# A change to a kernel

A Trainium2 kernel in Tile. Each change is traced through the code before it is run; then its result is given, and at the end why.

## The inputs

From the reference program:

~~~python
D_MODEL = 2048
BATCH = 1
SEQ = 512
DEPTH = 1
HG_HEADS = 8
HG_DK = 128
HG_DV = 128
HG_WIDTH = HG_HEADS * HG_DK
HG_CHUNK = 64
AT_HEADS = 16
AT_KV_HEADS = 4
AT_HEAD_DIM = 64
AT_GROUP = AT_HEADS // AT_KV_HEADS
AT_WIDTH = AT_HEADS * AT_HEAD_DIM
KV_WIDTH = AT_KV_HEADS * AT_HEAD_DIM
WINDOW = 128
BLOCK = 128
N_BUCKETS = 32
MAX_EXACT = N_BUCKETS // 2
MAX_DISTANCE = 128
D_FF = 4 * D_MODEL
N_BRANCH = 2
EPS = 1e-6
NEG_INF = -1e30
IN_WIDTH = 4 * HG_WIDTH + AT_WIDTH + 2 * KV_WIDTH + N_BRANCH * D_MODEL
IN_OFFSETS = (
    HG_WIDTH,
    2 * HG_WIDTH,
    3 * HG_WIDTH,
    4 * HG_WIDTH,
    4 * HG_WIDTH + AT_WIDTH,
    4 * HG_WIDTH + AT_WIDTH + KV_WIDTH,
    4 * HG_WIDTH + AT_WIDTH + 2 * KV_WIDTH,
    4 * HG_WIDTH + AT_WIDTH + 2 * KV_WIDTH + D_MODEL,
)
kernel_name = "hgrn2_swa_sink_gated_hybrid_block"
_first_inputs = setup_inputs
_narrow_inputs = setup_inputs
~~~

The reference program's inputs, by name, type and shape:

~~~text
x: float32 [1, 512, 2048]
c: float32 [1, 2048]
w_ada: float32 [1, 2048, 12288]
b_ada: float32 [1, 12288]
norm1_g: float32 [1, 2048]
norm2_g: float32 [1, 2048]
w_in: float32 [1, 2048, 9728]
hg_lb_logits: float32 [2, 1024]
hg_out_norm_g: float32 [1, 128]
q_norm_g: float32 [1, 64]
k_norm_g: float32 [1, 64]
attn_sinks: float32 [1, 16]
rel_bias_table: float32 [32, 16]
w_branch_hg: float32 [1, 1024, 2048]
w_branch_attn: float32 [1, 1024, 2048]
w_out: float32 [1, 2048, 2048]
w_ff1: float32 [1, 2048, 8192]
w_ff2: float32 [1, 8192, 2048]
~~~

## The kernel

This version passes the check below. Parts that the changes do not touch are left out, as marked.

~~~python
import math
from contextlib import ExitStack
import numpy as np
import concourse.bass as bass
import concourse.tile as tile
from concourse import mybir
from concourse._compat import with_exitstack
F32 = mybir.dt.float32
F32R = mybir.dt.float32r
AF = mybir.ActivationFunctionType
ALU = mybir.AluOpType
AX = mybir.AxisListType
PSUM = bass.MemoryType.PSUM
P = 128
T = 512
D = 2048
KT = 16
NH = 8
EPS = 1e-6
G0 = 12
# ... lines 21 to 33 stand in the diff
WT = 7 * 2 * P
MLP = ("B", "S")
MID = ("O", "L")
class Plan:
    def __init__(self):
        self.clk = {"PE": 0.0, "DVE": 0.0, "ACT": 0.0}
        self.last = 0.0
        self.gens = []
        self.live = {}
    def op(self, eng, ns):
        now = self.clk["PE"]
        t = max(self.clk[eng], now if eng != "PE" else 0.0) + ns
        self.clk[eng] = t
        self.last = max(self.last, t + 200.0)
    def spawn(self, gen, rank=1):
        self.gens.append([rank, len(self.gens), 0.0, gen])
        self.gens.sort(key=lambda e: (e[0], e[1]))
    def drive(self, lag=2500.0):
        progress = True
        while progress:
            progress = False
            for e in list(self.gens):
                now = self.clk["PE"]
                if e[2] > now or max(self.clk["DVE"], self.clk["ACT"]) > now + (lag if e[0] < 9 else 1000.0):
                    continue
                self.last = now
                try:
                    r = next(e[3])
                    e[2] = now + 1.0 if r == "wait" else 0.0 if r == "go" else self.last + 600.0
                except StopIteration:
                    self.gens.remove(e)
                    r = None
                progress = progress or r != "wait"
                if r != "wait":
                    break
    def until(self, cond):
        n = 0
        while not cond():
            self.drive()
            if not cond():
                self.clk["PE"] += 200.0
# ... lines 75 to 82 stand in the diff
    fst = ctx.enter_context(tc.tile_pool(name="fst", bufs=1))
    act = ctx.enter_context(tc.tile_pool(name="act", bufs=1))
    cst = ctx.enter_context(tc.tile_pool(name="cst", bufs=1))
    tiny = ctx.enter_context(tc.tile_pool(name="tiny", bufs=1))
    psA = ctx.enter_context(tc.tile_pool(name="psA", bufs=NACC, space=PSUM))
    psM = ctx.enter_context(tc.tile_pool(name="psM", bufs=NMX, space=PSUM))
    dram = ctx.enter_context(tc.tile_pool(name="dram", bufs=1, space=bass.MemoryType.DRAM))
    cst.tile([P, FILL], F32, name="fill")
    late = ctx.enter_context(ExitStack())
    pools = {"mid": late.enter_context(tc.tile_pool(name="mid", bufs=1))}
    def home(tag):
        return pools["mlp"] if tag in MLP else pools["mid"] if tag in MID else act
    uid = [0]
    def nm(s):
        uid[0] += 1
        return f"{s}_{uid[0]}"
    def free_size(ap):
        n = 1
        for s in ap.shape[1:]:
            n *= s
        return n
    def tt(out, in0, in1, op):
        nc.vector.tensor_tensor(out=out, in0=in0, in1=in1, op=op)
        pl.op("DVE", free_size(out) * 1.04 + 70)
    def stt(out, in0, scalar, in1, op0, op1):
        nc.vector.scalar_tensor_tensor(out=out, in0=in0, scalar=scalar, in1=in1, op0=op0, op1=op1)
        pl.op("DVE", free_size(out) * 1.04 + 70)
# ... lines 110 to 119 left out
    SETS = {AF.Exp: 6, AF.Ln: 6, AF.Sigmoid: 2}
# ... lines 121 to 126 left out
    def sact(out, in_, func, **kw):
        need = SETS.get(func)
        c = free_size(out) * 0.833 + 100 + (93 if "accum_out" in kw else 0)
        if need is not None:
            act_set(need)
        nc.scalar.activation(out=out, in_=in_, func=func, **kw)
        pl.op("ACT", c)
# ... lines 134 to 139 left out
    def take(tag, shape=None, dt=F32, name=None):
        pl.live[tag] = pl.live.get(tag, 0) + 1
        return home(tag).tile(shape or [P, T], dt, tag=tag, bufs=BUFS[tag], name=nm(name or tag))
    def drop(tag, n=1):
        pl.live[tag] -= n
        assert pl.live[tag] >= 0, tag
    def room(tag, n=1):
        return pl.live.get(tag, 0) + n <= (NMX if tag == "mx" else BUFS[tag])
    def need(tag, n=1):
        while not room(tag, n):
            yield "wait"
    def mx():
        pl.live["mx"] = pl.live.get("mx", 0) + 1
        return psM.tile([P, T], F32, tag="mx", name=nm("mx"))
    def acc():
        return psA.tile([P, T], F32, tag="acc", name=nm("acc"))
    def small(n=4):
        return tiny.tile([P, n], F32, tag="s", bufs=8, name=nm("s"))
    def cload(name, shape, src, dt=F32):
# ... lines 159 to 165 left out
        SP.dma_start(out=t, in_=xT[:, kt, :])
# ... lines 167 to 207 left out
    def split(src, hi, lo):
        sact(hi, src, AF.Copy)
        tt(lo, src, hi.bitcast(F32), ALU.subtract)
    def mm3(ps, whi, wlo, x, first, last):
        mm(ps, whi, x[0], first, False)
        mm(ps, whi, x[1], False, False)
        mm(ps, wlo, x[0], False, last)
# ... lines 215 to 219 left out
        sact(w, ps, AF.Ln, bias=eps, scale=s)
        sact(y, w, AF.Exp, scale=-0.5)
# ... lines 222 to 225 left out
        for _ in gen:
            pass
    items = []
    loads = []
    def add_load(src, n):
        loads.append((src, n))
        return len(loads) - 1
    def add_item(ld, c0, w, emit, pre=None, post=None, prep=None):
        items.append((ld, c0, w, emit, pre, post, prep or split_plain))
    def wt():
        return act.tile([P, WT], F32R, tag="wt", bufs=BUFS["wt"], name=nm("wt"))
    def split_plain(raw):
        t = wt()
        hi, lo = t[:, 0:T], t[:, T:2 * T]
        split(raw, hi, lo)
        return hi, lo
    def add_tile(srcs, xs, post, pre=None):
        cell = {}
        nk = 8 * len(srcs)
        for hf, src in enumerate(srcs):
            ld = add_load(src, 1024)
            for q in range(2):
                k0 = hf * 8 + q * 4
                def emit(hi, lo, k0=k0):
                    x = xs(k0 + 4)
                    if k0 == 0:
                        cell["ps"] = acc()
                    for k in range(4):
                        mm3(cell["ps"], hi[:, k * P:(k + 1) * P], lo[:, k * P:(k + 1) * P], x[k0 + k], k0 + k == 0,
                            k0 + k == nk - 1)
                        if k == 1:
                            pl.drive()
                end = k0 + 4 == nk
                add_item(ld, q * T, T, emit, pre if k0 == 0 else None, (lambda: post(cell["ps"])) if end else None)
    def ready(tiles):
        def get(k):
            pl.until(lambda: len(tiles) >= k)
            return tiles
        return get
    def halves(w, n):
        return [w[n, :, 0:1024], w[n, :, 1024:2048]]
    ahead_of = {}
    doubled = set()
    todo = []
    state = {"load": 0, "split": 0, "item": 0}
    raws = {}
    wts = {}
    def pump_loads():
# ... lines 274 to 280 stand in the diff
                n -= 2 * P
                raw = raw[:, 0:n]
                full, src = src, src[:, 0:n]
# ... lines 284 to 290 stand in the diff
                            in_=full[:, None, 3 * c:4 * c].to_broadcast([P, 2, c]), accum_op=ALU.add)
                raw = (raw, s, tag)
            raws[state["load"]] = raw
            state["load"] += 1
    def pump_splits(upto):
        while state["split"] < min(upto + 1, len(items)):
            ld, c0, w, *_, prep = items[state["split"]]
            wts[state["split"]] = prep(raws[ld][:, c0:c0 + w]) if prep is split_plain else prep(*raws[ld])
            state["split"] += 1
    def step(ahead=AHEAD, drive=True):
        i = state["item"]
        state["item"] += 1
        pump_loads()
        pump_splits(i + ahead_of.get(i, ahead))
        pump_loads()
        _, _, _, emit, pre, post, _ = items[i]
        if pre:
            pre()
        emit(*wts.pop(i))
        if post:
            post()
        if todo:
            todo.pop(0)()
        if drive:
            pl.drive()
    def ada_step(a, raw, kt):
        if kt == 0:
            ts(a, raw, c_act[:, 0:1], ALU.mult)
        else:
            stt(a, raw, c_act[:, kt:kt + 1], a, ALU.mult, ALU.add)
# ... lines 321 to 323 left out
    def ada_acc():
        return pools["mid"].tile([P, T], F32, tag="aa", bufs=1, name=nm("aa"))
    def ada_rest():
        n = 0
        raw = []
        def fetch(n):
            while len(raw) < min(n + BUFS["ada"], 256):
                t = pools["mid"].tile([P, T], F32, tag="ada", bufs=BUFS["ada"], name=nm("ada"))
                SP.dma_start(out=t, in_=wada2[len(raw)])
                raw.append(t)
        fetch(0)
        for g in range(4):
            for q in range(4):
                cb = ada_acc()
                SP.dma_start(out=cb, in_=bass.AP(cd.tensor, cd.offset + T * q, [[0, P], [1, T]]))
                lead = state["item"] + 2
                while state["item"] < lead:
# ... lines 341 to 354 stand in the diff
                tt(t, t, adaq[:, :, q], ALU.add)
            tt(adaT[:, d], t, adaT[:, d], ALU.add)
            yield
    h = []
    ev = {}
    def evac_to(key, tag, func):
        def post(ps):
            pl.until(lambda: room(tag))
            t = take(tag)
            sact(t, ps, func)
            ev[key] = t
        return post
    def evac_silu(key, tag):
        def post(ps):
            pl.until(lambda: room(tag))
            t = take(tag)
            sact(t, ps, AF.Sigmoid)
            tt(t, ps, t, ALU.mult)
            ev[key] = t
        return post
# ... lines 375 to 377 left out
    def start_evac(i, j, ps):
        last = j == KT // 2 - 1
# ... lines 380 to 407 left out
    held = {}
    for j in range(KT // 2):
        for g in range(G0 // 2):
            if g % 2 == 0:
                ld = add_load(wg0[j, g // 2], 1024)
            def emit(hi, lo, j=j, g=g):
                for s in range(2):
                    i = 2 * g + s
                    if i not in HELD:
                        ps = mx()
                    elif j == 0:
                        ps = held[i] = acc() if i in HELD[:NACC] else mx()
                    else:
                        ps = held[i]
                    stop = i not in HELD or j == KT // 2 - 1
                    for k in range(2):
                        c = slice((2 * s + k) * P, (2 * s + k + 1) * P)
                        mm3(ps, hi[:, c], lo[:, c], h[2 * j + k], (i not in HELD or j == 0) and k == 0, stop and k == 1)
                    start_evac(i, j, ps)
            add_item(ld, (g % 2) * T, T, emit)
    n_start = len(items)
    widx = [0]
    def next_win():
        n = widx[0]
        widx[0] += 1
        return halves(win, n)
    hx = ready(h)
    for hd in range(NH):
        if hd == 2:
            for kk in akeys:
                add_tile(next_win(), hx, evac_to((1, kk), "O", AF.Copy))
        for kk in ("f", "q", "v", "g"):
# ... lines 440 to 442 left out
            if kk == "f":
                add_tile(next_win(), hx, evac_to(key, "C", AF.Sigmoid))
            elif kk == "v":
                add_tile(next_win(), hx, evac_to(key, "C", AF.Copy))
            else:
                add_tile(next_win(), hx, evac_silu(key, "C"))
    n_mix = len(items)
    m = {}
# ... lines 451 to 463 stand in the diff
            if br == 0:
                pl.until(lambda: room("C"))
                m[n] = take("C")
                tt(m[n], ps, s, ALU.mult)
            else:
# ... lines 469 to 474 stand in the diff
        return post
    def split_raw(src, dst):
        for t in src:
            yield from need("O", 2)
            hi, lo = take("O", dt=F32R), take("O", dt=F32R)
            split(t, hi, lo)
            drop("O")
            dst.append((hi, lo))
            yield
    def split_hg():
        yield from split_raw(ohg, xb[1])
    def split_m():
        for n in range(KT):
            while n not in msdone:
                yield "wait"
            hi, lo = take("A", dt=F32R), take("A", dt=F32R)
            split(m[n], hi, lo)
            drop("C")
# ... lines 493 to 512 stand in the diff
    def xload(n):
        def pre():
            xr[n] = take("T")
            SP.dma_start(out=xr[n], in_=xT[:, n, :])
        return pre
    def out_post(n):
        def post(ps):
            t = take("C")
            stt(t, ps, adaT[:, 32 + n:33 + n], xr.pop(n), ALU.mult, ALU.add)
            drop("T")
            x1.append(t)
            if n == 0:
                sqs["a"] = take("T")
                sact(sqs["a"], t, AF.Square)
            else:
                sq = take("T")
                sact(sq, t, AF.Square)
                tt(sqs["a"], sqs["a"], sq, ALU.add)
                drop("T")
            if n == KT - 2:
                pl.until(lambda: not pl.gens)
                late.close()
                pools["mlp"] = late.enter_context(tc.tile_pool(name="mlp", bufs=1))
                stt(G2, adaT[:, 64:80], 1.0, g2_sb, ALU.add, ALU.mult)
            if n == 4:
                act_set(6)
# ... lines 539 to 550 stand in the diff
            mm3(ps[:, c], hi[:, k * P:(k + 1) * P], lo[:, k * P:(k + 1) * P], part(mg[4 * q + k], c), q + k == 0,
                q + k == 6)
    def x1_half(c, ps):
        stt(x1[-1][:, c], ps[:, c], adaT[:, 47:48], sqs["x"][:, c], ALU.mult, ALU.add)
        sact(sqs["q"][:, c], x1[-1][:, c], AF.Square)
    def sum_half(c):
# ... lines 557 to 560 left out
    def make_h2(kt, c=slice(0, T)):
        scale_h2(kt, c)
        shift_h2(kt, c)
    def scale_h2(kt, c=slice(0, T)):
        if kt == len(h2):
            h2.append((take("A", dt=F32R), take("A", dt=F32R)))
# ... lines 567 to 570 left out
    def shift_h2(kt, c=slice(0, T)):
        hi, lo = part(h2[kt], c)
# ... lines 573 to 575 left out
        stt(lo, t[:, c], b, hi.bitcast(F32), ALU.add, ALU.subtract)
# ... lines 577 to 582 left out
    def last_emit(q):
        def emit(hi, lo):
            a, b = HALF
            i = state["item"]
            kept.append((hi, lo))
            pl.until(lambda: len(mg) >= 4 * q + 4)
            if q == 0:
                sqs["pa"], sqs["pb"] = acc(), acc()
            out_part(q, a, sqs["pa"])
            if q < 3:
                return
            sqs["q"] = take("T")
            x1_half(a, sqs["pa"])
            drop("A", 32)
            out_part(0, b, sqs["pb"])
            pump_splits(i)
            sum_half(a)
            sqs["r"], sqs["w"] = take("T"), take("T")
            norm_half(a)
            out_part(1, b, sqs["pb"])
            make_h2(0, a)
            pump_splits(i + 1)
            out_part(2, b, sqs["pb"])
            out_part(3, b, sqs["pb"])
            x1_half(b, sqs["pb"])
            drop("T")
            make_h2(1, a)
            kept.clear()
# ... lines 611 to 621 left out
    def first_emit(kt):
        def emit(hi, lo):
# ... lines 624 to 668 left out
    for kt in range(KT):
        if kt % 2 == 0:
            ld = add_load(wfg[kt // 2], 1024)
# ... lines 672 to 676 left out
    tb = {}
# ... lines 678 to 692 left out
        tb[j] = [x, y]
# ... lines 694 to 696 left out
        hi, lo = take("B", dt=F32R), take("B", dt=F32R)
# ... lines 698 to 701 left out
        tb[j] = [x, (z[:, 0, :], z[:, 1, :]), (hi[:, a], lo[:, a]), (hi[:, b], lo[:, b])]
    def t_last(j):
        a, b = HALF
        hi, lo = part(h2[2 * j], b)
        split(tb[j][0][:, a], hi, lo)
        drop("T")
        tb[j][0] = (hi, lo)
    def hidden(r, g):
        hi, lo = take("B", dt=F32R), take("B", dt=F32R)
        split(r, hi, lo)
        drop("T")
        a_t[g].append((hi, lo))
# ... lines 714 to 718 left out
    def ff1_post(g):
        def post(ps):
            hidden(relu2(ps), g)
        return post
    waiting = []
    def split_waiting(g):
        rs = list(waiting)
        waiting.clear()
        if rs:
            todo.append(lambda: [hidden(r, g) for r in rs])
    def ff2_post(g, n):
        def post(ps):
            stt(x1[n], ps, adaT[:, 80 + n:81 + n], x1[n], ALU.mult, ALU.add)
            if g == NG - 1:
                SP.dma_start(out=outT[n], in_=x1[n])
            if n == KT - 1:
# ... lines 735 to 797 stand in the diff
            sact(r0, r0, AF.Square)
            sact(r1[:, a], e2[:, 0, :], AF.Relu, scale=-1.0)
            sact(r1[:, b], e1[:, 1, :], AF.Relu, scale=-1.0)
# ... lines 801 to 816 stand in the diff
            while todo:
                todo.pop(0)()
        for n in range(KT):
            if n % 2 == 0:
                ld = add_load(wff2[g, n // 2], 1024)
            early = g == NG - 1 and n < 4
            def part2(n, ks):
                hi, lo, ps = kept2[n]
                for k in ks:
                    mm3(ps, hi[:, k * P:(k + 1) * P], lo[:, k * P:(k + 1) * P], a_t[g][k], k == 0, k == 3)
            def emit(hi, lo, n=n, early=early, part2=part2):
                kept2[n] = (hi, lo, mx() if n < 3 and not early or early and n == 3 else acc())
                if not early:
                    pl.until(lambda: len(a_t[g]) == GF)
                    part2(n, range(4))
                    return
                part2(n, range(2))
                if n == 0:
                    flush()
                if n == 3:
                    for m in range(4):
                        part2(m, range(2, 4))
            def post(n=n, early=early):
                for m in range(4) if early else (n,):
                    ff2_post(g, m)(kept2.pop(m)[2])
                    if m == 3 and early or m < 3 and not early:
                        drop("mx")
# ... lines 844 to 848 left out
    def tiles45(i):
        def post(ps):
            waiting.append(relu2(ps))
            if i == 1:
                rest = lambda: None
                todo.append(lambda: (t_last(0), t_last(1)))
                for j in range(2, KT // 2):
                    if j == 6:
                        todo.extend([rest] * (16 - len(todo)))
                    if j > 5:
                        todo.append(lambda j=j: (t_sums(j), t_split(j), t_last(j)))
                    else:
                        todo.extend([lambda j=j: (t_sums(j), t_split(j)), lambda j=j: t_last(j), rest])
# ... lines 862 to 893 left out
    def startup():
        nf = [0]
        raw = {}
# ... lines 897 to 903 left out
        ps = mx()
# ... lines 905 to 915 left out
        r1, w = take("T"), take("T")
# ... lines 917 to 922 left out
        cell = {}
# ... lines 924 to 949 left out
        def make_h(j):
# ... lines 951 to 956 left out
            for kt in (c0, c0 + 1):
# ... lines 958 to 963 left out
                else:
                    stt(t, t, s, r1, ALU.mult, ALU.mult)
                    sact(hi, t, AF.Identity, bias=b)
                    stt(lo, t, b, hi.bitcast(F32), ALU.add, ALU.subtract)
                drop("C")
                h.append((hi, lo))
# ... lines 970 to 978 left out
        for j in range(8):
            if j == 6:
                mask_load()
            for g in range(G0 // 2):
                step(2, drive=False)
                if j < 7:
                    for r in SCH[g]:
                        if r < 4:
                            ada_round(j + 1, r)
                        elif r == 4:
                            ada_end(j + 1)
                        else:
# ... lines 991 to 997 stand in the diff
        sq, y = take("L"), take("L")
        sact(sq, raw, AF.Square)
        yield
        p2 = mx()
        mm(p2, bones, sq)
# ... lines 1003 to 1005 left out
        stt(raw, raw, kg_sb, y, ALU.mult, ALU.mult)
        drop("L", 2)
    def q_rstd(tiles, out):
        yield from need("L", 4)
        yield from need("mx")
        p2 = mx()
        sqs4 = []
        for t in tiles:
            sqs4.append(take("L"))
# ... lines 1015 to 1019 left out
        drop("L", 4)
        yield
        yield from need("L")
        sq = take("L")
# ... lines 1024 to 1038 left out
        sact(y, y, AF.Exp, scale=-0.5)
# ... lines 1040 to 1045 left out
    def att_unit(c, n, i, st):
# ... lines 1047 to 1060 left out
        m22, es22 = (t.rearrange("q (a b) -> q a b", b=2) for t in (m4, es))
# ... lines 1062 to 1074 left out
        for j in range(4):
            L = ls[j // 2][:, j % 2, 0:w]
# ... lines 1077 to 1080 left out
        for j in range(4):
            L = ls[j // 2][:, j % 2, 0:w]
# ... lines 1083 to 1113 left out
    def attention(c):
        st = {}
        for kk in akeys:
            while (c, kk) not in ev:
                yield "wait"
# ... lines 1119 to 1128 left out
        def v_nat():
# ... lines 1130 to 1134 left out
            sact(vT.rearrange("p (n c) -> p n c", c=P), pst.rearrange("p (n c) -> p n c", c=P), AF.Copy)
            drop("mx")
        def part(g):
            yield from g
            fin.append(1)
        for g in (k_norm(kn), v_nat(), q_rstd(qn, rq)):
            pl.spawn(part(g), 2)
        while len(fin) < 3:
            yield "wait"
        vn = vT.rearrange("p (n c) -> p n c", c=P)
        yield from need("O", 4)
        o = [take("O") for _ in range(4)]
        oat.extend(o)
        st.update(q=qn, k=kn, vn=vn, rq=rq, bias=bias, o=o)
        st["done"] = 0
        def unit(n, i):
            yield from att_unit(c, n, i, st)
            st["done"] += 1
        for i in range(8):
            while st["done"] < i - 1:
                yield "wait"
            pl.spawn(unit(i // 2, i % 2), 2)
# ... lines 1157 to 1164 stand in the diff
        hgc["m"] = take("L", [P, P], mybir.dt.uint32)
        G.dma_start(out=hgc["m"], in_=mask_d)
    def hg_consts():
        vcopy(mask, hgc["m"])
        drop("L")
        hgc["rmask"] = take("C")
        nc.vector.memset(hgc["rmask"], 1.0)
        nc.vector.memset(hgc["rmask"].rearrange("p (n c) -> p n c", c=64)[:, :, 0:1], 0.0)
        hgc["smz"] = take("C", [P, 4, P])
        nc.vector.memset(hgc["smz"], 0.0)
        hgc["kez"] = take("C", [P, 8, 64])
# ... lines 1176 to 1179 left out
    def hgrn(hd):
        def wait(k):
            while (k, hd) not in ev:
                yield "wait"
        yield from wait("f")
        f = ev["f", hd]
        yield from need("C")
        yield from need("T")
        k, f2 = take("C"), take("T")
# ... lines 1189 to 1194 left out
        sact(f2, f2, AF.Ln, scale=2.0 ** 64)
# ... lines 1196 to 1204 left out
        b3 = chunks(b)
# ... lines 1206 to 1209 left out
        sact(bm, bm, AF.Exp, scale=-1.0)
        sact(bl, bl, AF.Exp, scale=-1.0)
        sact(b, b, AF.Exp)
        yield
        yield from wait("q")
        while hgc["kfree"] < hd:
            yield "wait"
# ... lines 1217 to 1240 left out
        while hgc["sfree"] < hd:
            yield "wait"
# ... lines 1243 to 1250 left out
        yield from wait("v")
# ... lines 1252 to 1306 left out
        sact(y, y, AF.Exp, scale=-0.5)
# ... lines 1308 to 1312 left out
        tt(sq, po, y[:, :, None].to_broadcast([P, 4, P]), ALU.mult)
        drop("mx")
        yield
        yield from need("mx")
# ... lines 1317 to 1320 left out
        yield from wait("g")
        yield from need("O")
        t = take("O")
        stt(t, po, hgg_sb, ev["g", hd], ALU.mult, ALU.mult)
        drop("mx")
        drop("C")
# ... lines 1327 to 1332 stand in the diff
    hg_consts()
    pl.spawn(attention(0), 2)
    for hd in range(NH):
# ... lines 1336 to 1345 stand in the diff
    a, b = _AQ + (8 * c + j) * 64, _AQ + (8 * c + 4 + j) * 64
    return list(range(a, a + 64)) + list(range(b, b + 64))
def _bucket(dist):
    n = np.maximum(dist, 0)
    nf = np.maximum(n, 1).astype(np.float32)
    large = 16 + (np.log(nf / np.float32(16)) / np.float32(math.log(8.0)) * np.float32(16)).astype(np.int32)
    return np.where(n < 16, n, np.minimum(large, 31))
def kernel(**inputs):
    import concourse.bacc as _bacc
    import concourse.tile as _tile
    from concourse.bass_utils import run_bass_kernel_spmd as _run
    I = {k: np.asarray(v) for k, v in inputs.items()}
    cc = np.ascontiguousarray
# ... lines 1359 to 1364 stand in the diff
    a1 = cc(w_ada[:, 0:4096].reshape(KT, P, 2, 8, 256).transpose(3, 0, 1, 2, 4).reshape(8, KT, P, 512))
    a2 = cc(w_ada[:, 4096:].reshape(KT, 4, 32, 4, 16, P).transpose(3, 1, 4, 5, 2, 0).reshape(256, P, T))
    w_in = I["w_in"][0]
    r = lambda a, n=P: list(range(a, a + n))
    att = [[r(_AK + 128 * c), r(_AV + 128 * c)] + [_aq_cols(c, j) for j in range(4)] for c in range(2)]
    tiles = list(att[0])
    for hd in range(NH):
        if hd == 2:
            tiles += att[1]
        tiles += [r(o + 128 * hd) for o in (_HF, _HQ, _HI, _HG)]
# ... lines 1375 to 1381 stand in the diff
            rows += [q - _AQ for q in _aq_cols(c, j)]
    wbat = kxn(I["w_branch_attn"][0][rows])
    wbhg = kxn(I["w_branch_hg"][0])
# ... lines 1385 to 1393 stand in the diff
    dist = u - 127
    valid = (dist >= 0) & (dist < 128)
    onehot = (np.arange(32)[:, None] == _bucket(np.where(valid, dist, 0))[None, :]).astype(np.float32)
    neg = np.where(valid, np.float32(0), np.float32(-1e30))[None, :].repeat(16, 0).astype(np.float32)
    s_i, c_i = np.arange(P)[:, None], np.arange(P)[None, :]
    mask = ((s_i // 64 == c_i // 64) & (s_i <= c_i)).astype(np.uint32)
    arrays = {
        "xT": cc(I["x"][0].T.reshape(KT, P, T).transpose(1, 0, 2)),
        "cT": chans(I["c"][0]),
# ... lines 1403 to 1409 stand in the diff
        "kgT": cc(np.tile(I["k_norm_g"][0], 2).reshape(P, 1)),
        "sinks": cc(I["attn_sinks"]),
        "table": cc(I["rel_bias_table"]),
        "ident": np.eye(P, dtype=np.float32),
        "mask": mask, "onehot": onehot, "neg": neg,
    }
    nc = _bacc.Bacc("TRN2", target_bir_lowering=False, num_devices=1, dynamic_dma_scratch_size=1024)
    args = [nc.dram_tensor(n, a.shape, mybir.dt.from_np(a.dtype), kind="ExternalInput").ap() for n, a in arrays.items()]
    args.append(nc.dram_tensor("outT", (KT, P, T), F32, kind="ExternalOutput").ap())
    with _tile.TileContext(nc) as tc:
        tile_block(tc, *args)
    r = _run(nc, [arrays], core_ids=[0])
    y = r.results[0]["outT"]
    return cc(np.asarray(y).reshape(D, T).T.reshape(1, T, D))
~~~

## The check

Each version is built for the chip and then run in the instruction-level simulator with its race detector on. The run must end, and the outputs must be finite and agree with the reference within bounds. A version can fail by a data race, a semaphore race, a deadlock, NaN or inf, wrong values, a read of memory that it has not written, or a refusal by the build. The simulator fills memory that was never written with NaN and refuses most reads of bytes that still belong to an earlier tile. Tile gives a tile its slot at its first write; tiles of one tag take their slots in the order in which the code first writes them, while other ready work may be reordered; a deadlock over slots is found when the kernel is built. The race detector takes semaphore waits and drains, with what follows from them, as order. Queue order serves between TensorE's matmuls and transposes, except in the row-tile case below; on another engine it does not order a compute instruction's write after an earlier compute instruction's read, whatever the distance. It also counts as data races, when nothing orders them, two engines on one PSUM bank and 32-partition quadrant, reads included; two matmuls from different row tiles of one tiling mode into one bank and quadrant; and two Pool instructions in which different Q7 cores both read or both write the same 16 partitions, the cores being counted from each operand's start partition. A wait on an engine's compute instruction covers its earlier compute instructions. Most reads of SBUF or PSUM bytes last written under another tensor's name are refused, padding included.

## Change 1, to the kernel above

~~~diff
--- before.py
+++ after.py
@@ -21,13 +21,13 @@
 HELD = (0, 2, 4, 8)
 GF = 4
 AHEAD = 2
-PACE = 1.35
+PACE = 1.0
 NACC = 3
 NMX = 5
 NADA = 12
 FIRST = ("ident", "adaT")
 FILL = 288
-SKEW = (1, 3)
+NCG = 8
 NDV = 4
 SCH = ((0,), (1,), (2, 3), (4, 5), (), ())
 BUFS = {"A": 32, "O": 25, "C": 16, "T": 6, "L": 5, "ada": 3, "raw": 3, "wt": 4, "B": 32, "S": 2}
@@ -75,8 +75,8 @@
             n += 1
             assert n < 5000, "stuck"
 @with_exitstack
-def tile_block(ctx, tc, xT, cT, wada1, wada2, badaT, g1T, g2T, wg0, win, wbat, wbhg, wout, wfg, wfp, wst,
-               wff2, lbT, hggT, qgT, kgT, sinks, table, ident_d, mask_d, onehot_d, neg_d, outT):
+def tile_block(ctx, tc, xT, cT, wada1, wada2, badaT, g1T, g2T, wg0, win, wgt, wbat, wbhg, wout, wfg, wfp,
+               wst, wff2, lbT, hggT, qgT, kgT, sinks, table, ident_d, mask_d, onehot_d, neg_d, outT):
     nc = tc.nc
     pl = Plan()
     PE, G, SP = nc.tensor, nc.gpsimd, nc.sync
@@ -274,7 +274,8 @@
         done = items[state["split"]][0] if state["split"] < len(items) else len(loads)
         while state["load"] < len(loads) and state["load"] < done + BUFS["raw"]:
             src, n = loads[state["load"]]
-            if state["load"] in doubled and not room("S") and not room("T", 5):
+            slot = "S" if "mlp" in pools else "L"
+            if state["load"] in doubled and not room(slot) and not room("T", 5):
                 return
             raw = act.tile([P, n], F32, tag="raw", bufs=BUFS["raw"], name=nm("raw"))
             if state["load"] in doubled:
@@ -284,7 +285,7 @@
             SP.dma_start(out=raw, in_=src)
             if state["load"] in doubled:
                 c = 2 * P
-                tag = "S" if room("S") else "T"
+                tag = slot if room(slot) else "T"
                 s = take(tag)
                 SP.dma_start(out=s, in_=src[:, 0:2 * c])
                 G.dma_start(out=s.rearrange("p (n c) -> p n c", c=c),
@@ -341,14 +342,14 @@
                     yield "wait"
                 for i in range(16):
                     fetch(n)
-                    while state["item"] < n_start + PACE * n or 0 < len(mg) < KT:
+                    while state["item"] < n_start + PACE * n:
                         yield "wait"
                     t = raw[n]
                     nc.vector.scalar_tensor_tensor(out=t, in0=t, scalar=1.0, in1=cb, op0=ALU.mult, op1=ALU.mult,
                                                    accum_out=adaq[:, i, q:q + 1])
                     pl.op("DVE", 680)
                     n += 1
-                    yield
+                    yield "go"
             d = slice(32 + 16 * g, 48 + 16 * g)
             t = adaq[:, :, 0]
             for q in range(1, 4):
@@ -451,13 +452,26 @@
     sig = {}
     xb = {0: [], 1: []}
     mg = []
+    sigd = {(br, n): dram.tile([P, T], F32, name=f"sig{br}_{n}") for br in range(2) for n in range(KT)}
     def gate_post(br, n):
         def post(ps):
             pl.until(lambda: room("T"))
             t = take("T")
             sact(t, ps, AF.Sigmoid)
-            sig[br, n] = t
+            def spill():
+                SP.dma_start(out=sigd[br, n], in_=t)
+                drop("T")
+            todo.append(spill)
         return post
+    def sig_load(k):
+        def pre():
+            for i in range(k, min(k + 3, 2 * KT)):
+                if i not in fetched and (i == k or room("T", 2)):
+                    fetched.add(i)
+                    t = sig[i // KT, i % KT] = take("T")
+                    SP.dma_start(out=t, in_=sigd[i // KT, i % KT])
+        return pre
+    fetched = set()
     def branch_post(br, n):
         def post(ps):
             s = sig.pop((br, n))
@@ -469,6 +483,8 @@
                 tt(s, ps, s, ALU.mult)
                 tt(m[n], m[n], s, ALU.add)
             drop("T")
+            if br == 1:
+                msdone[n] = True
             if (br, n) == (0, KT - 1):
                 drop("O", 16)
                 pl.spawn(split_hg(), 0)
@@ -493,20 +509,168 @@
             mg.append((hi, lo))
             yield
     msdone = {}
-    def gates_done(ps):
-        gate_post(1, KT - 1)(ps)
+    HALF = [slice(0, T // 2), slice(T // 2, T)]
+    hb = {}
+    hbdone = set()
+    att_done = []
+    def part(xs, c):
+        return xs[0][:, c], xs[1][:, c]
+    def full(xs):
+        t = take("T")
+        tt(t, xs[0].bitcast(F32), xs[1].bitcast(F32), ALU.add)
+        return t
+    def two(tag):
+        z = take(tag, [P, 2, T // 2], F32R)
+        return z[:, 0, :], z[:, 1, :]
+    def h_blocks():
+        a, b = HALF
+        while len(att_done) < 2:
+            yield "wait"
+        homes = ["O"] * 9 + ["L"] * 3 + ["C"] * 15
+        for j in range(KT // 2):
+            own = j < 3
+            tags = [homes.pop(0) for _ in range(4 if own else 3)]
+            while "C" in tags and len(ohg) < NH:
+                yield "wait"
+            for tag in set(tags):
+                yield from need(tag, tags.count(tag))
+            yield from need("T", 4)
+            e, o = full(h[2 * j]), full(h[2 * j + 1])
+            x, y = take("T"), take("T")
+            tt(x[:, a], e[:, b], e[:, a], ALU.subtract)
+            tt(x[:, b], x[:, a], o[:, b], ALU.subtract)
+            tt(y[:, a], e[:, b], o[:, b], ALU.subtract)
+            tt(y[:, b], o[:, b], o[:, a], ALU.subtract)
+            tt(y[:, b], y[:, b], x[:, a], ALU.subtract)
+            drop("T", 2)
+            yield
+            hi, lo = take(tags[0], dt=F32R), take(tags[1], dt=F32R)
+            split(y, hi, lo)
+            t2 = two(tags[2])
+            split(x[:, b], *t2)
+            t1 = None
+            if own:
+                t1 = two(tags[3])
+                split(x[:, a], *t1)
+            drop("T", 2)
+            hb[j] = [t1, t2, (hi[:, a], lo[:, a]), (hi[:, b], lo[:, b])]
+            if own:
+                hbdone.add(j)
+            yield
+        for j in range(3, KT // 2):
+            while state["item"] < last_plain + j // 2 + 2:
+                yield "wait"
+            yield from need("T")
+            e = full(h[2 * j])
+            tt(e[:, a], e[:, b], e[:, a], ALU.subtract)
+            hb[j][0] = part(h[2 * j], b)
+            split(e[:, a], *hb[j][0])
+            drop("T")
+            hbdone.add(j)
+            yield
+    B22, B11, B12, S1, S3, S2, S4 = range(0, WT, 2 * P)
+    def split_seven(raw, s13, tag):
+        hi, lo = wt(), wt()
+        s24 = take("T")
+        drop("T")
+        c = 2 * P
+        sact(hi[:, 0:3 * c], raw[:, 0:3 * c], AF.Copy)
+        tt(s24[:, 0:c], s13[:, 0:c], raw[:, c:2 * c], ALU.add)
+        tt(s24[:, c:2 * c], s24[:, 0:c], raw[:, 2 * c:3 * c], ALU.add)
+        sact(hi[:, 3 * c:5 * c], s13, AF.Copy)
+        sact(hi[:, 5 * c:7 * c], s24, AF.Copy)
+        tt(lo[:, 0:3 * c], raw[:, 0:3 * c], hi[:, 0:3 * c].bitcast(F32), ALU.subtract)
+        tt(lo[:, 3 * c:5 * c], s13, hi[:, 3 * c:5 * c].bitcast(F32), ALU.subtract)
+        tt(lo[:, 5 * c:7 * c], s24, hi[:, 5 * c:7 * c].bitcast(F32), ALU.subtract)
+        drop(tag)
+        return hi, lo
+    def add_seven(srcs, blocks, now, joined, done=None):
+        cell = {}
+        def take_banks():
+            pl.until(lambda: room("mx", 4 if now else 1))
+            if now:
+                cell["b"] = [mx() for _ in range(4)]
+            else:
+                cell["b"] = [mx()] + [acc() for _ in range(3)]
+        def unit(u):
+            def emit(hi, lo):
+                a, b = HALF
+                if u == 0:
+                    take_banks()
+                b0, b1, b2, b3 = cell["b"]
+                for kp in range(2):
+                    j = 2 * u + kp
+                    m11, m21, m22, t1, t2, t3, t4 = blocks(j)
+                    first, last = j == 0, j == KT // 2 - 1
+                    for ps, c, w, x in ((b0, a, B11, m11), (b1, a, B12, m21), (b1, b, S2, t2), (b2, a, S3, t3),
+                                        (b2, b, S1, t1), (b3, a, B22, t4), (b3, b, S4, m22)):
+                        w += kp * P
+                        mm3(ps[:, c], hi[:, w:w + P], lo[:, w:w + P], x, first and c is a,
+                            last and (c is b or ps is b0))
+                    if kp == 0:
+                        pl.drive()
+            return emit
+        def sums1():
+            b0, b1, _, _ = cell["b"]
+            pl.until(lambda: room("T", 2))
+            e1 = cell["e1"] = take("T", [P, 2, T // 2])
+            e2 = cell["e2"] = take("T", [P, 2, T // 2])
+            sact(e2[:, 0, :], b0[:, HALF[0]], AF.Copy)
+            tt(e1, b1.rearrange("p (n c) -> p n c", n=2), e2[:, 0:1, :].to_broadcast([P, 2, T // 2]), ALU.add)
+        def sums2():
+            e1, e2, b2 = cell["e1"], cell["e2"], cell["b"][2].rearrange("p (n c) -> p n c", n=2)
+            tt(e2, e1[:, 1:2, :].to_broadcast([P, 2, T // 2]), b2, ALU.subtract)
+            tt(e1[:, 1, :], e2[:, 0, :], b2[:, 1, :], ALU.subtract)
+        def sums3():
+            e1, e2, b3 = cell["e1"], cell["e2"], cell["b"][3].rearrange("p (n c) -> p n c", n=2)
+            tt(e2, e2, b3, ALU.add)
+            drop("mx", 4 if now else 1)
+            joined(e1, e2)
+        def post():
+            todo.extend([sums1, sums2, sums3])
+            if done:
+                done()
+        for u in range(4):
+            ld = add_load(srcs[u], 1024)
+            doubled.add(ld)
+            add_item(ld, 0, 1024, unit(u), None, post if u == 3 else None, split_seven)
+    def gate_blocks(j):
+        a, b = HALF
+        pl.until(lambda: j in hbdone)
+        e, o = h[2 * j], h[2 * j + 1]
+        return [part(e, a), part(o, a), part(o, b)] + hb[j]
+    def gate_joined(k):
+        def joined(e1, e2):
+            a, b = HALF
+            d0, d1 = (sigd[i // KT, i % KT] for i in (k, k + 1))
+            sact(e1[:, 0, :], e1[:, 0, :], AF.Sigmoid)
+            sact(e2[:, 0, :], e2[:, 0, :], AF.Sigmoid, scale=-1.0)
+            sact(e1[:, 1, :], e1[:, 1, :], AF.Sigmoid, scale=-1.0)
+            sact(e2[:, 1, :], e2[:, 1, :], AF.Sigmoid)
+            def spill():
+                for d, c, t in ((d0, a, e1[:, 0, :]), (d1, a, e2[:, 0, :]), (d1, b, e1[:, 1, :]), (d0, b, e2[:, 1, :])):
+                    SP.dma_start(out=d[:, c], in_=t)
+                drop("T", 2)
+            todo.append(spill)
+        return joined
+    def gates_done():
         drop("A", 32)
-        pl.spawn(split_m(), 0)
+        drop("O", 9)
+        drop("L", 3)
+        drop("C", 15)
+        pl.spawn(split_raw(oat, xb[0]), 0)
+        pl.spawn(split_m(), 1)
+    for k in range(NCG):
+        last_plain = len(items)
+        add_tile(next_win(), hx, gate_post(k // KT, k % KT))
+    for k in range(NCG, 2 * KT, 2):
+        add_seven([wgt[(k - NCG) // 2, u] for u in range(4)], gate_blocks, k % 4 == 0, gate_joined(k),
+                  gates_done if k == 2 * KT - 2 else None)
+    oat = []
+    msdone = {}
     for br, wb in ((0, wbat), (1, wbhg)):
-        for n in range(KT + SKEW[br]):
-            if n < KT:
-                add_tile(next_win(), hx, gates_done if (br, n) == (1, KT - 1) else gate_post(br, n))
-            if n >= SKEW[br]:
-                def post(ps, br=br, n=n - SKEW[br]):
-                    branch_post(br, n)(ps)
-                    if br == 1:
-                        msdone[n] = True
-                add_tile([wb[n - SKEW[br]]], ready(xb[br]), post)
+        for n in range(KT):
+            add_tile([wb[n]], ready(xb[br]), branch_post(br, n), sig_load(KT * br + n))
     x1 = []
     xr = {}
     sqs = {}
@@ -539,12 +703,9 @@
         return post
     for n in range(KT - 1):
         add_tile(halves(wout, n), ready(mg), out_post(n), xload(n))
-    HALF = [slice(0, T // 2), slice(T // 2, T)]
     h2 = []
     bare = {}
     kept = []
-    def part(xs, c):
-        return xs[0][:, c], xs[1][:, c]
     def out_part(q, c, ps):
         hi, lo = kept[q]
         for k in range(4):
@@ -735,63 +896,14 @@
                 drop("B", 2 * GF)
                 split_waiting(g + 1)
         return post
-    B22, B11, B12, S1, S3, S2, S4 = range(0, WT, 2 * P)
-    def split_seven(raw, s13, tag):
-        hi, lo = wt(), wt()
-        s24 = take("T")
-        drop("T")
-        c = 2 * P
-        sact(hi[:, 0:3 * c], raw[:, 0:3 * c], AF.Copy)
-        tt(s24[:, 0:c], s13[:, 0:c], raw[:, c:2 * c], ALU.add)
-        tt(s24[:, c:2 * c], s24[:, 0:c], raw[:, 2 * c:3 * c], ALU.add)
-        sact(hi[:, 3 * c:5 * c], s13, AF.Copy)
-        sact(hi[:, 5 * c:7 * c], s24, AF.Copy)
-        tt(lo[:, 0:3 * c], raw[:, 0:3 * c], hi[:, 0:3 * c].bitcast(F32), ALU.subtract)
-        tt(lo[:, 3 * c:5 * c], s13, hi[:, 3 * c:5 * c].bitcast(F32), ALU.subtract)
-        tt(lo[:, 5 * c:7 * c], s24, hi[:, 5 * c:7 * c].bitcast(F32), ALU.subtract)
-        drop(tag)
-        return hi, lo
+    def hidden_blocks(j):
+        a, b = HALF
+        pl.until(lambda: len(tb.get(j, ())) == 4 and isinstance(tb[j][0], tuple))
+        e, o = h2[2 * j], h2[2 * j + 1]
+        return [part(e, a), part(o, a), part(o, b)] + tb[j]
     def seven_pair(p, now):
-        g = p // 2
-        cell = {}
-        def take_banks():
-            if now:
-                cell["b"] = [mx() for _ in range(4)]
-            else:
-                cell["b"] = [mx()] + [acc() for _ in range(3)]
-        def unit(u):
-            def emit(hi, lo):
-                a, b = HALF
-                if u == 0:
-                    take_banks()
-                b0, b1, b2, b3 = cell["b"]
-                for kp in range(2):
-                    j = 2 * u + kp
-                    pl.until(lambda: len(tb.get(j, ())) == 4 and isinstance(tb[j][0], tuple))
-                    e, o = h2[2 * j], h2[2 * j + 1]
-                    t1, t2, t3, t4 = tb[j]
-                    first, last = j == 0, j == KT // 2 - 1
-                    for ps, c, w, x in ((b0, a, B11, part(e, a)), (b1, a, B12, part(o, a)), (b1, b, S2, t2),
-                                        (b2, a, S3, t3), (b2, b, S1, t1), (b3, a, B22, t4), (b3, b, S4, part(o, b))):
-                        w += kp * P
-                        mm3(ps[:, c], hi[:, w:w + P], lo[:, w:w + P], x, first and c is a,
-                            last and (c is b or ps is b0))
-            return emit
-        def sums1():
-            b0, b1, _, _ = cell["b"]
-            e1 = cell["e1"] = take("T", [P, 2, T // 2])
-            e2 = cell["e2"] = take("T", [P, 2, T // 2])
-            sact(e2[:, 0, :], b0[:, HALF[0]], AF.Copy)
-            tt(e1, b1.rearrange("p (n c) -> p n c", n=2), e2[:, 0:1, :].to_broadcast([P, 2, T // 2]), ALU.add)
-        def sums2():
-            e1, e2, b2 = cell["e1"], cell["e2"], cell["b"][2].rearrange("p (n c) -> p n c", n=2)
-            tt(e2, e1[:, 1:2, :].to_broadcast([P, 2, T // 2]), b2, ALU.subtract)
-            tt(e1[:, 1, :], e2[:, 0, :], b2[:, 1, :], ALU.subtract)
-        def sums3():
+        def joined(e1, e2):
             a, b = HALF
-            e1, e2, b3 = cell["e1"], cell["e2"], cell["b"][3].rearrange("p (n c) -> p n c", n=2)
-            tt(e2, e2, b3, ALU.add)
-            drop("mx", 4 if now else 1)
             r0, r1 = take("T"), take("T")
             sact(r0[:, a], e1[:, 0, :], AF.Relu)
             sact(r0[:, b], e2[:, 1, :], AF.Relu)
@@ -801,16 +913,10 @@
             sact(r1, r1, AF.Square)
             drop("T", 2)
             if now:
-                todo.extend([lambda: hidden(r0, g), lambda: hidden(r1, g)])
+                todo.extend([lambda: hidden(r0, p // 2), lambda: hidden(r1, p // 2)])
             else:
                 waiting.extend([r0, r1])
-        def post():
-            todo.extend([sums1, sums2, sums3])
-        for u in range(4):
-            ahead_of[len(items)] = 1 if u < 3 else 2
-            ld = add_load(wst[p - 3, u], 1024)
-            doubled.add(ld)
-            add_item(ld, 0, 1024, unit(u), None, post if u == 3 else None, split_seven)
+        add_seven([wst[p - 3, u] for u in range(4)], hidden_blocks, now, joined)
     def ff2_group(g):
         kept2 = {}
         def flush():
@@ -991,7 +1097,6 @@
                             make_h(j + 1)
         drop("T")
         drop("L")
-    oat = []
     def k_norm(raw):
         yield from need("L", 3)
         yield from need("mx")
@@ -1157,8 +1262,7 @@
         while st["done"] < 8:
             yield "wait"
         drop("O", 4 + 6)
-        if c == 1:
-            yield from split_raw(oat, xb[0])
+        att_done.append(c)
     ohg = []
     hgc = {}
     def mask_load():
@@ -1327,6 +1431,12 @@
         ohg.append(t)
         if hd == NH - 1:
             drop("C", 3)
+    held_by = [2 if e[6] is split_seven else 1 for e in items]
+    for i in range(len(items)):
+        n = AHEAD
+        while sum(held_by[i:i + n + 1]) > BUFS["wt"]:
+            n -= 1
+        ahead_of.setdefault(i, n)
     ctx.enter_context(tc.manual_schedule())
     startup()
     assert state["item"] == n_start
@@ -1336,10 +1446,11 @@
         pl.spawn(hgrn(hd), 3 if hd < 2 else 4)
         if hd == 1:
             pl.spawn(attention(1), 3)
+    pl.spawn(h_blocks(), 5)
     pl.spawn(ada_rest(), 9)
     while state["item"] < len(items):
-        if state["item"] == n_mix:
-            pl.until(lambda: len(oat) == 8)
+        if state["item"] == n_mix + 4 * NCG:
+            pl.until(lambda: len(att_done) == 2)
         step()
 _HQ, _HF, _HI, _HG, _AQ, _AK, _AV, _GH, _GA = 0, 1024, 2048, 3072, 4096, 5120, 5376, 5632, 7680
 def _aq_cols(c, j):
@@ -1359,6 +1470,11 @@
     def kxn(w):
         k, n = w.shape
         return cc(w.reshape(k // P, P, n // P, P).transpose(2, 1, 0, 3).reshape(n // P, P, k))
+    def sevens(w):
+        n = w.shape[1] // (2 * P)
+        blk = w.reshape(4, 2, 2, P, n, 2, P)
+        return cc(np.stack([blk[:, :, c, :, :, r] for r, c in ((1, 1), (0, 0), (0, 1), (1, 0))])
+                  .transpose(4, 1, 3, 0, 2, 5).reshape(n, 4, P, 1024))
     def chans(v):
         return cc(v.reshape(-1, P).T)
     w_ada = I["w_ada"][0]
@@ -1375,7 +1491,8 @@
     tiles += [r(_GA + 128 * n) for n in range(KT)] + [r(_GH + 128 * n) for n in range(KT)]
     wg0 = cc(w_in[:, sum(tiles[:G0], [])].reshape(8, 2, P, G0 // 4, 4, P).transpose(0, 3, 2, 4, 1, 5)
              .reshape(8, G0 // 4, P, 1024))
-    win = kxn(w_in[:, sum(tiles[G0:], [])])
+    win = kxn(w_in[:, sum(tiles[G0:NCG - 2 * KT], [])])
+    wgt = sevens(w_in[:, sum(tiles[NCG - 2 * KT:], [])])
     rows = []
     for c in range(2):
         for j in range(4):
@@ -1385,9 +1502,7 @@
     wout = kxn(I["w_out"][0])
     w1 = I["w_ff1"][0]
     wfp = kxn(w1[:, GF * P:6 * P])
-    blk = w1.reshape(4, 2, 2, P, 32, 2, P)[:, :, :, :, 3:]
-    wst = cc(np.stack([blk[:, :, c, :, :, r] for r, c in ((1, 1), (0, 0), (0, 1), (1, 0))])
-             .transpose(4, 1, 3, 0, 2, 5).reshape(29, 4, P, 1024))
+    wst = sevens(w1[:, 6 * P:])
     wfg = cc(w1[:, :GF * P].reshape(8, 2, P, GF * P).transpose(0, 2, 1, 3).reshape(8, P, 2 * GF * P))
     wff2 = cc(I["w_ff2"][0].reshape(16, 4, P, 8, 2, P).transpose(0, 3, 2, 4, 1, 5).reshape(16, 8, P, 1024))
     u = np.arange(383)
@@ -1403,7 +1518,7 @@
         "wada1": a1, "wada2": a2,
         "badaT": chans(I["b_ada"][0]),
         "g1T": chans(I["norm1_g"][0]), "g2T": chans(I["norm2_g"][0]),
-        "wg0": wg0, "win": win, "wbat": wbat, "wbhg": wbhg, "wout": wout, "wfg": wfg, "wfp": wfp, "wst": wst, "wff2": wff2,
+        "wg0": wg0, "win": win, "wgt": wgt, "wbat": wbat, "wbhg": wbhg, "wout": wout, "wfg": wfg, "wfp": wfp, "wst": wst, "wff2": wff2,
         "lbT": cc(I["hg_lb_logits"].reshape(2, NH, P).transpose(2, 0, 1)),
         "hggT": cc(I["hg_out_norm_g"].reshape(P, 1)),
         "qgT": cc(np.tile(I["q_norm_g"][0], 2).reshape(P, 1)),
~~~

### Trace

1. The diff, hunk by hunk.
 - Constants: `PACE` becomes 1.0, `SKEW` goes, `NCG = 8` arrives. `BUFS` is unchanged.
 - Signature: `wgt` is added.
 - `pump_loads`: the doubled sum tile takes tag `L` until the `mlp` pool exists, then `S`, with `T` as the spare.
 - `ada_rest`: one wait condition goes, and `yield "go"` replaces `yield`.
 - Gates: results are spilled to DRAM tiles `sigd` and fetched by `sig_load`.
 - `h_blocks`: builds `hb` from 9 `O`, 3 `L`, 15 `C` and transient `T` tiles.
 - `split_seven` and `add_seven` move up and become shared. Gates 8 to 31 use them in pairs, and branches follow all gates.
 - `oat`, `HALF` and `part` move, and a second `msdone = {}` is added. `seven_pair` calls `add_seven`.
 - `ahead_of` is now computed from `held_by`.
 - Host: `sevens`, `wgt`, a shorter `win`, and `wst` through the helper.

2. Host indices. There are 6+6+32+32 = 76 tiles. `tiles[G0:NCG - 2 * KT]` is `[12:-24]`, 40 tiles. The consumers are 6 attention tiles, 32 head tiles less the 6 already in the first 12, and 8 plain gates: 40. `wgt` has 24 tiles, so n = 12 pairs, and index `(k - NCG) // 2` runs 0 to 11. `w1[:, 6 * P:]` has 7424 columns, n = 29, the old size. After the transpose each row is (block, kp, 128), which matches offset `w += kp * P` with 256 per block. Closed.

3. Do the seven products give the right gate? Write ea, eb, oa, ob for the token halves. `h_blocks` sets t1 = eb-ea, t2 = eb-ea-ob, t3 = eb-ob, t4 = ob-oa-eb+ea. Weights: S1 = W22+W21, S3 = W11+W21, S2 = W22+W21+W11, S4 = all four. With U = S2·t2 + W11·ea:
 - e1[0] = W11·ea + W12·oa, row 0, half a.
 - e1[1] = U - S3·t3 - S1·t1. W22 gives -ob, W21 gives -eb, W11 gives 0: minus row 1, half b.
 - e2[0] = U - S3·t3 + W22·t4 = -(W22·oa + W21·ea): minus row 1, half a.
 - e2[1] = U - S1·t1 + S4·ob = W11·eb + W12·ob: row 0, half b.
 The `scale=-1.0` sigmoids sit on e2[0] and e1[1], and the spill list sends them to d1 a and d1 b. Correct.

4. PSUM flags. `first and c is a` starts each bank once, on its a half; the b half follows with bits clear and overwrites. The Trainium skill's PSUM page states that `first_mm` clears the whole bank's bits and that a later unflagged matmul overwrites where they are clear. The columns are disjoint. `pl.drive()` after kp 0 issues work to other banks only. Closed.

5. PSUM slots. Pair k=8 has `now` true and holds 4 `mx`. k=10 takes 1 `mx` and 3 `acc` while 4 are live: 5 of 5. The k=8 `sums3` runs in k=10's unit 1 step, and k=12 then sees 1+4 = 5. For the last pair, k=30, `sums1` runs in its own final step. Branch tile 0 reuses the first `acc`, read only by `sums1`. Branch tiles have 2 items, so `sums2` and `sums3` are written before tiles 1 and 2 need the next two. Closed.

6. Is `h[2 * j]` overwritten before its plain readers? `last_plain` ends as the first item of gate 7, n_mix+28. Item `last_plain + j//2` reads h[2j]. The wait is for `state["item"] >= last_plain + j//2 + 2`; the counter rises at the start of a step, so that item is already fully emitted. Only half b is replaced, after `e = full(h[2 * j])` has read both. Seven-products use halves a of e, and both halves of o. For j=7 the threshold is reached inside the first seven item, before unit 3 needs it. No cycle.

7. Tags over the gate phase.
 - `O`: 8 `oat`, 8 `ohg`, 9 blocks = 25 of 25. After `gates_done` 16 are left; `split_raw` adds one net per tile and peaks at 23+2 = 25.
 - `C`: 5 blocks of three = 15, taken only after `len(ohg)` is 8, and the final `drop("C", 3)` follows that append without a yield. `gates_done` returns them before the 16 `m` tiles.
 - `A`: 32 dropped once; `split_m` takes 32.
 - `L`: 3 in blocks leave 2 for sum tiles; a third goes to `T` only with at most 1 live.

8. Could `h_blocks` overrun `L`? It checks `need("L", 3)`, then yields with x and y held before taking. A prefetch in that gap could take 3, for a total of 6. Seven loads are prefetched only from about item n_mix+26, while block 2 waits for both attentions, whose last keys arrive at head 2, some 24 tiles earlier, and for room in `O`, `L` and `T`. The same distance covers attention's `need("L", 4)` ahead of `pl.until(lambda: len(att_done) == 2)`. It rests on the planner's clock, so a small risk stays; whether `hgrn` takes `L` is in left-out lines.

9. `T`, six slots. `split_seven` takes `s24` unchecked. One early case: x, y, two sum tiles and s24 = 5. Later: e1, e2, one sum tile, s24 = 4. At branch tile 0, e1 and e2 are live; `sig_load` adds one, then two under `room("T", 2)`: 5. Each branch post drops one. Each spill drops after its DMA is written. Likely closed.

10. Weight slots, 4. Plain takes 1, seven takes 2. For i = n_mix+30 the window is 1+1+2 = 4, n=2. For 31 it is 1+2, and adding 2 would be 5, so n=1. Inside sevens 2+2 = 4. `setdefault` keeps earlier special values. In startup all windows are plain, n=2, as `step(2)` asked.

11. DRAM tiles. Each `sigd` entry has its own name; default tags without `tag=` are a builder matter. The spill for k=8 writes four halves covering d0 and d1 before any fetch, since `sig_load` runs after all gates. The last spill is popped three steps after k=30's post, long before `sig_load` reaches index 30. `todo` never backs up: four entries per four items. Written before read.

12. `ada_rest` at pace 1.0 needs 255 items past n_start for its last row. 160 + 48 + 64 = 272 exist before the output tiles, so it ends before `pl.until(lambda: not pl.gens)`. `yield "go"` still advances n each time and stops on the clock lag. Closed.

13. Moved and new names: `oat`, `att_done`, `hb` and the second `msdone` exist before any generator runs. `branch_post` sets `msdone[n]` after the sum into m[n]. In `seven_pair` the new `room("T", 2)` and `room("mx", 4)` waits ask only for slots that had to be free anyway, if the left-out accounting is balanced.

14. Weighing. No certain fault appears. The riskiest new access is the in-place overwrite of half b of `h[2 * j]`, closed by `while state["item"] < last_plain + j // 2 + 2`. The leftover risk is a slot deadlock on `L`, or on counts in left-out lines. The forecast is that the version passes.

Verdict before the run: it passes the check (chance of passing: 80 in 100).

### Result

The version passed the check. It also gave the right result on a Trainium2 chip.

## Why change 1 passed

A near version deadlocked:

~~~text
DeadlockException: Deadlock detected!
Tile wt_1369_7094 (needed by I-7097, InstActivation from kernel.py::132) is waiting for a slot of tag 'wt' of pool 'act' (bufs=4); all of that tag's slots are held by wt_1360_7020, wt_1361_7021, wt_1366_7083, wt_1367_7084.
Tile raw_1374_7110 (needed by I-7111, InstDMACopy from kernel.py::285) is waiting for a slot of tag 'raw' of pool 'act' (bufs=3); all of that tag's slots are held by raw_1356_6965, raw_1363_7031, raw_1372_7105.
If the tiles on a line above must be live at the same time, raise bufs= for their tag or give some of them another tag.
  line 1529, in kernel: with _tile.TileContext(nc) as tc:
~~~

From that version to this one:

~~~diff
--- before.py
+++ after.py
@@ -632,5 +632,4 @@
                 done()
         for u in range(4):
-            ahead_of[len(items)] = 1 if u < 3 else 2
             ld = add_load(srcs[u], 1024)
             doubled.add(ld)
@@ -1433,4 +1432,10 @@
         if hd == NH - 1:
             drop("C", 3)
+    held_by = [2 if e[6] is split_seven else 1 for e in items]
+    for i in range(len(items)):
+        n = AHEAD
+        while sum(held_by[i:i + n + 1]) > BUFS["wt"]:
+            n -= 1
+        ahead_of.setdefault(i, n)
     ctx.enter_context(tc.manual_schedule())
     startup()
~~~

The tightest place is tag `wt` with four slots. A plain item's split takes one `wt` tile, a `split_seven` item takes two, and splits are written before the current item's matmuls. The added loop keeps each window it sets inside the pool: `while sum(held_by[i:i + n + 1]) > BUFS["wt"]`. It gives 1+1+2 = 4 at n_mix+30, 1+2 = 3 at n_mix+31 (two ahead would be 5) and 2+2 = 4 between seven-items.

The near version set `ahead_of[len(items)] = 1 if u < 3 else 2`. At u = 3, with another pair behind it, that window is 2+2+2 = 6. Its message fits: `wt_1360`/`wt_1361` and `wt_1366`/`wt_1367` look like two hi/lo pairs, and the waiting `wt_1369` comes one name (the unit's `s24`) after the second pair, so two seven-splits were likely written in a row. The wait for the `raw` slot is likely a consequence, since raws are released by splits. The message does not name the item. A plain item kept the default `AHEAD` of 2 there, so the window at n_mix+31 also summed to more than four, 1+2+2 = 5; but two held pairs and a waiting activation fit the u = 3 window better.

In the kernel before the change the same expression stood only in `seven_pair`; whatever follows a pair there is in left-out lines. The rule on slots comes from the check's text and the message. The gate algebra, the spill order and the delayed overwrite of `h[2 * j]` also hold on recount.

The trace in hindsight. The forecast was right. Step 10 decided it: its windows 1+1+2, 1+2 and 2+2 are the ones the near version's run bears on. One count is short: in step 8 the distance from head 2 to item n_mix+26 is given as some 24 tiles, but those are the head tiles alone, and six plain gates more make it about 30, which only helps its argument. The recounts agree: 40 tiles left in `win`, 5 of 5 `mx`, 25 of 25 `O`, 272 items. The result settles the doubt in step 8 about `L`, the note in step 11 on default tags of the `sigd` tiles, and the reliance of steps 10 and 13 on left-out lines for special `ahead_of` values and slot accounting. Step 8 rested partly on the planner's clock and on unseen `hgrn` lines.

To carry over. When items that hold two slots of a tag are placed back to back or beside items that hold one, sum the slots over each look-ahead window, including the current item and both boundaries, and compare with the tag's `bufs`.
